# A change to a kernel

A Trainium2 kernel in Tile. Each change is traced through the code before it is run; then its result is given, and at the end why.

## The inputs

From the reference program:

~~~python
D_MODEL = 1024
BATCH = 1
SEQ = 512
DEPTH = 1
MEM_LEN = 256
CONV_CH = 512
CONV_GROUPS = 8
CONV_WIDTH = 3
MOBA_HEADS = 8
MOBA_HEAD_DIM = 64
MOBA_WIDTH = MOBA_HEADS * MOBA_HEAD_DIM
MOBA_BLOCK = 256
MOBA_TOPK = 3
MOBA_QCHUNK = 16
MEM_HEADS = 4
MEM_HEAD_DIM = 128
MEM_WIDTH = MEM_HEADS * MEM_HEAD_DIM
N_BRANCH = 3
IN_SPLITS = [CONV_CH, CONV_CH, CONV_CH, MOBA_WIDTH, MOBA_WIDTH, MOBA_WIDTH, MEM_WIDTH,
             D_MODEL, D_MODEL, D_MODEL]
IN_COLS = sum(IN_SPLITS)
D_FF = 2816
FFN_CONV_WIDTH = 3
EPS = 1e-6
kernel_name = "hybrid_gated_conv_moba_memxattn_block"
_drawn_inputs = setup_inputs
def setup_inputs(seed: int = 0) -> dict:
    key = jax.random.key(seed)
    ks = jax.random.split(key, 24)
    nrm = lambda k, shape, scale: jax.random.normal(k, shape, jnp.float32) * scale
    D = D_MODEL
    return {
        "x": nrm(ks[0], (BATCH, SEQ, D), 1.0),
        "mem": nrm(ks[1], (BATCH, MEM_LEN, D), 1.0),
        "g_mix": 1.0 + nrm(ks[2], (D,), 0.02),
        "w_in": nrm(ks[3], (D, IN_COLS), D ** -0.5),
        "b_gate": nrm(ks[4], (N_BRANCH * D,), 0.02),
        "conv_w": nrm(ks[5], (CONV_WIDTH, CONV_CH), CONV_WIDTH ** -0.5),
        "conv_b": nrm(ks[6], (CONV_CH,), 0.02),
        "moba_q_gain": 1.0 + nrm(ks[7], (MOBA_HEAD_DIM,), 0.02),
        "moba_k_gain": 1.0 + nrm(ks[8], (MOBA_HEAD_DIM,), 0.02),
        "g_mem": 1.0 + nrm(ks[9], (D,), 0.02),
        "w_mem_kv": nrm(ks[10], (D, 2 * MEM_WIDTH), D ** -0.5),
        "memq_gain": 1.0 + nrm(ks[11], (MEM_HEAD_DIM,), 0.02),
        "memk_gain": 1.0 + nrm(ks[12], (MEM_HEAD_DIM,), 0.02),
        "w_br_conv": nrm(ks[13], (CONV_CH, D), CONV_CH ** -0.5),
        "w_br_moba": nrm(ks[14], (MOBA_WIDTH, D), MOBA_WIDTH ** -0.5),
        "w_br_mem": nrm(ks[15], (MEM_WIDTH, D), MEM_WIDTH ** -0.5),
        "w_o": nrm(ks[16], (D, D), D ** -0.5),
        "g_ffn": 1.0 + nrm(ks[17], (D,), 0.02),
        "w_up": nrm(ks[18], (D, 2 * D_FF), D ** -0.5),
        "ffn_conv_w": nrm(ks[19], (FFN_CONV_WIDTH, D_FF), FFN_CONV_WIDTH ** -0.5),
        "ffn_conv_b": nrm(ks[20], (D_FF,), 0.02),
        "w_down": nrm(ks[21], (D_FF, D), D_FF ** -0.5),
    }
def setup_inputs(seed=0):
    import zlib
    import numpy as np
    out = dict(_drawn_inputs(seed))
    spreads = {}
    factors = {'g_mix': 2.931,
     'b_gate': 8.0,
     'conv_b': 21.052,
     'moba_q_gain': 25.127,
     'moba_k_gain': 30.624,
     'g_mem': 8.0,
     'memq_gain': 8.0,
     'memk_gain': 8.0,
     'g_ffn': 14.063,
     'ffn_conv_b': 19.57}
    for name, (base, spread) in spreads.items():
        noise = np.random.default_rng([zlib.crc32(name.encode()), seed]).standard_normal(out[name].shape)
        drawn = base * np.exp(spread * noise) if base else spread * noise
        out[name] = __import__('jax').numpy.asarray(drawn.astype(out[name].dtype))
    for name, factor in factors.items():
        out[name] = (out[name] * factor).astype(out[name].dtype)
    return out
~~~

## The kernel

This version passes the check below.

~~~python
from contextlib import ExitStack
import concourse.bass as bass
import concourse.bass_isa as bass_isa
import concourse.tile as tile
from concourse import mybir
from concourse._compat import with_exitstack
F32 = mybir.dt.float32
FR = mybir.dt.float32r
AF = mybir.ActivationFunctionType
ALU = mybir.AluOpType
RED = bass_isa.ReduceOp
P = 128
S = 512
D = 1024
KD = D // P
ML = 256
NF = 22
EPS = 1e-6
NEG = -3.0e38
VEC = {}
_c = 0
for _n, _w in (
    ("g_mix", 8), ("g_mem", 8), ("g_ffn", 8), ("b_gate", 24),
    ("conv_w", 12), ("conv_b", 4),
    ("q_gain", 1), ("k_gain", 1), ("mq_gain", 1), ("mk_gain", 1),
    ("f_w", 66), ("f_b", 22),
):
    VEC[_n] = (_c, _w)
    _c += _w
NVEC = _c
T_B, T_C, T_X, T_Q, T_K, T_V, T_QM, T_G = 0, 4, 8, 12, 16, 20, 24, 28
def weight_units():
    u = []
    def inner(m, c, nk):
        u.extend((m, k, c) for k in range(nk))
    def outer(m, cs, nk):
        u.extend((m, k, c) for k in range(nk) for c in cs)
    outer("w_in", range(T_QM, T_QM + 4), KD)
    for c in range(4):
        inner("w_mem_kv", c, KD)
    outer("w_mem_kv", range(4, 8), KD)
    for c in range(4):
        for t in (T_C, T_X, T_B):
            inner("w_in", t + c, KD)
    for p in range(2):
        inner("w_in", T_Q + p, KD)
        inner("w_in", T_K + p, KD)
    outer("w_in", range(T_V, T_V + 4), KD)
    for p in range(2, 4):
        inner("w_in", T_Q + p, KD)
        inner("w_in", T_K + p, KD)
    for g, m in ((0, "w_br_conv"), (2, "w_br_mem"), (1, "w_br_moba")):
        for j in range(8):
            inner("w_in", T_G + 8 * g + j, KD)
            inner(m, j, 4)
    outer("w_o", range(4), KD)
    for c in range(4, 8):
        inner("w_o", c, KD)
    outer("w_up", (0, NF, 1, NF + 1), KD)
    for f in range(2, NF):
        inner("w_up", f, KD)
        inner("w_up", NF + f, KD)
    outer("w_down", range(4), NF)
    for c in range(4, 8):
        inner("w_down", c, NF)
    return u
def piece_sizes(n):
    s = [4, 4]
    while sum(s) < n:
        s.append(min(8, n - sum(s)))
    return s
@with_exitstack
def layer_kernel(ctx: ExitStack, tc: tile.TileContext, xT, memT, vecs, ws, outT):
    nc = tc.nc
    units = weight_units()
    sizes = piece_sizes(len(units))
    cp = ctx.enter_context(tc.tile_pool(name="cp", bufs=1))
    wp = ctx.enter_context(tc.tile_pool(name="wp", bufs=3))
    tp = ctx.enter_context(tc.tile_pool(name="tp", bufs=8))
    ps = ctx.enter_context(tc.tile_pool(name="ps", bufs=1, space=bass.MemoryType.PSUM))
    n_names = [0]
    def nm(s):
        n_names[0] += 1
        return f"{s}_{n_names[0]}"
    def tmp(n=S, dt=F32):
        return tp.tile([P, n], dt, tag="tmp", name=nm("tmp"))
    PSB = {"acc": 4, "s": 3, "m": 1}
    def bank(tag="acc"):
        return ps.tile([P, 512], F32, tag=tag, name=nm(tag), bufs=PSB[tag])
    vec = cp.tile([P, NVEC], F32, name="vec")
    nc.scalar.dma_start(vec, vecs)
    def V(name, i=0):
        c = VEC[name][0] + i
        return vec[:, c : c + 1]
    eps = cp.tile([P, 1], F32, name="eps")
    nc.vector.memset(eps, EPS)
    ones_f = cp.tile([P, P], F32, name="ones_f")
    nc.gpsimd.memset(ones_f, 1.0)
    ones = cp.tile([P, P], FR, name="ones")
    nc.vector.tensor_copy(ones, ones_f)
    bones_f = cp.tile([P, P], F32, name="bones_f")
    nc.gpsimd.memset(bones_f, 0.0)
    nc.gpsimd.memset(bones_f[0:64, 0:64], 1.0)
    nc.gpsimd.memset(bones_f[64:128, 64:128], 1.0)
    bones = cp.tile([P, P], FR, name="bones")
    nc.vector.tensor_copy(bones, bones_f)
    sel = cp.tile([P, 2], F32, name="sel")
    nc.gpsimd.memset(sel, 0.0)
    nc.gpsimd.memset(sel[0:1, :], 1.0)
    st = {"u": 0, "piece": -1, "left": 0, "off": 0, "pos": 0, "raw": {}, "next": 0, "dram": 0}
    def load_piece():
        i = st["next"]
        if i >= len(sizes):
            return
        n = sizes[i]
        raw = wp.tile([P, 8 * P], F32, tag="raw", name=nm("raw"), bufs=3)
        d0 = st["dram"]
        nc.sync.dma_start(
            raw[:, : n * P], ws[d0 : d0 + n * P * P].rearrange("(p c) -> p c", p=P)
        )
        st["dram"] = d0 + n * P * P
        st["raw"][i] = raw
        st["next"] = i + 1
    def take(want, n=1):
        for i in range(n):
            assert units[st["u"] + i] == want[i], (units[st["u"] + i], want[i])
        if st["left"] == 0:
            st["piece"] += 1
            i = st["piece"]
            while st["next"] <= i:
                load_piece()
            m = sizes[i]
            raw = st["raw"].pop(i)
            hi = wp.tile([P, 8 * P], FR, tag="hi", name=nm("hi"), bufs=3)
            lo = wp.tile([P, 8 * P], FR, tag="lo", name=nm("lo"), bufs=3)
            nc.scalar.activation(hi[:, : m * P], raw[:, : m * P], AF.Copy)
            nc.vector.tensor_sub(
                lo[:, : m * P], raw[:, : m * P], hi[:, : m * P].bitcast(F32)
            )
            st["hl"] = (hi, lo)
            st["left"] = m
            st["off"] = 0
        assert st["left"] >= n
        hi, lo = st["hl"]
        o = st["off"] * P
        st["off"] += n
        st["left"] -= n
        st["u"] += n
        return hi[:, o : o + n * P], lo[:, o : o + n * P]
    def mm3(out, l, r, start, stop):
        nc.tensor.matmul(out, l[0], r[0], start=start, stop=False)
        nc.tensor.matmul(out, l[1], r[0], start=False, stop=False)
        nc.tensor.matmul(out, l[0], r[1], start=False, stop=stop)
    def split(dst, src, scale=None):
        hi, lo = dst
        if scale is None:
            nc.scalar.activation(hi, src, AF.Copy)
            nc.vector.tensor_sub(lo, src, hi.bitcast(F32))
        else:
            nc.scalar.activation(hi, src, AF.Copy, scale=scale)
            nc.vector.scalar_tensor_tensor(
                lo, src, scale, hi.bitcast(F32), op0=ALU.mult, op1=ALU.subtract
            )
    def proj_inner(mat, col, rhs, n=S, tag="acc"):
        out = bank(tag)
        nk = len(rhs)
        for k in range(nk):
            mm3(out[:, :n], take([(mat, k, col)]), rhs[k], k == 0, k == nk - 1)
        return out
    def proj_outer(mat, cols, rhs, tags, feed=None):
        outs = [bank(t) for t in tags]
        nk = len(rhs)
        for k in range(nk):
            if feed is not None:
                feed(k)
            for o, c in zip(outs, cols):
                mm3(o, take([(mat, k, c)]), rhs[k], k == 0, k == nk - 1)
        return outs
    def rsqrt_mean(out, ssum, d):
        n = out.shape[-1]
        s, h = tmp(), tmp()
        s, h = s[:, :n], h[:, :n]
        nc.scalar.activation(s, ssum, AF.Ln, bias=eps, scale=1.0 / d)
        nc.scalar.activation(s, s, AF.Exp, scale=-0.5)
        nc.vector.tensor_scalar(h, ssum, -0.5 / d, -0.5 * EPS, op0=ALU.mult, op1=ALU.add)
        nc.vector.tensor_mul(h, h, s)
        nc.vector.tensor_mul(h, h, s)
        nc.vector.scalar_tensor_tensor(out, h, 1.5, s, op0=ALU.add, op1=ALU.mult)
    def colsum(sq, w, n):
        hl = tmp(dt=FR)[:, :n], tmp(dt=FR)[:, :n]
        split(hl, sq)
        out = bank("m")
        nc.tensor.matmul(out[:, :n], w, hl[0], start=True, stop=False)
        nc.tensor.matmul(out[:, :n], w, hl[1], start=False, stop=True)
        return out[:, :n]
    def head_norm(acc, rb, gain, w, d, n=S):
        q = tmp()[:, :n]
        nc.vector.tensor_mul(q, acc, rb)
        sq = tmp()[:, :n]
        nc.scalar.activation(sq, q, AF.Square)
        ss = colsum(sq, w, n)
        rs = tmp()[:, :n]
        rsqrt_mean(rs, ss, d)
        nc.vector.scalar_tensor_tensor(q, q, gain, rs, op0=ALU.mult, op1=ALU.mult)
        return q
    def row_factors(cols, rb, nt):
        pt = bank("m")
        for t in range(nt):
            nc.tensor.matmul(
                pt[:, 2 * t : 2 * t + 2], rb[:, t * P : (t + 1) * P], sel,
                start=True, stop=True,
            )
        nc.vector.tensor_copy(cols, pt[:, : 2 * nt : 2])
    bg = []
    pace = {"rate": 0.0, "credit": 0.0}
    def tick(w=1.0):
        pace["credit"] += w * pace["rate"]
        while bg and pace["credit"] >= 1.0:
            bg.pop(0)()
            pace["credit"] -= 1.0
    def flush():
        while bg:
            bg.pop(0)()
    hp = ctx.enter_context(tc.tile_pool(name="hp", bufs=16))
    mp = ctx.enter_context(tc.tile_pool(name="mp", bufs=8))
    mid = ctx.enter_context(ExitStack())
    yp = mid.enter_context(tc.tile_pool(name="yp", bufs=8))
    att = mid.enter_context(ExitStack())
    vp = att.enter_context(tc.tile_pool(name="vp", bufs=8))
    sp = att.enter_context(tc.tile_pool(name="sp", bufs=2))
    hx = []
    ss_x = cp.tile([P, S], F32, name="ss_x")
    rb = cp.tile([P, S], F32, name="rb")
    rcol = cp.tile([P, 4], F32, name="rcol")
    ss_m = sp.tile([P, ML], F32, tag="mb", name="ss_m", bufs=2)
    rmb = cp.tile([P, ML], F32, name="rmb")
    rmcol = cp.tile([P, 2], F32, name="rmcol")
    def feed_x(k):
        xr = tmp()
        nc.gpsimd.dma_start(xr, xT[:, k, :])
        hl = (
            hp.tile([P, S], FR, tag="h", name=nm("h")),
            hp.tile([P, S], FR, tag="h", name=nm("h")),
        )
        split(hl, xr, V("g_mix", k))
        hx.append(hl)
        if k == 0:
            nc.scalar.activation(ss_x, xr, AF.Square)
        else:
            sq = tmp()
            nc.scalar.activation(sq, xr, AF.Square)
            nc.gpsimd.tensor_add(ss_x, ss_x, sq)
    class Lazy:
        def __len__(self):
            return KD
        def __getitem__(self, k):
            return hx[k]
    qm_acc = proj_outer(
        "w_in", range(T_QM, T_QM + 4), Lazy(), ["acc"] * 4, feed=feed_x
    )
    rsqrt_mean(rb, colsum(ss_x, ones, S), D)
    mh = []
    for k in range(KD):
        mr = tmp()[:, :ML]
        nc.gpsimd.dma_start(mr, memT[:, k, :])
        t = mp.tile([P, 2 * ML], FR, tag="mj", name=nm("mh"))
        hl = (t[:, :ML], t[:, ML:])
        split(hl, mr, V("g_mem", k))
        mh.append(hl)
        if k == 0:
            nc.scalar.activation(ss_m, mr, AF.Square)
        else:
            sq = tmp()[:, :ML]
            nc.scalar.activation(sq, mr, AF.Square)
            nc.gpsimd.tensor_add(ss_m, ss_m, sq)
    rsqrt_mean(rmb, colsum(ss_m, ones, ML), D)
    row_factors(rmcol, rmb, 2)
    row_factors(rcol, rb, 4)
    qm_n = []
    for i in range(4):
        q = yp.tile([P, S], F32, tag="yr", name=nm("qmn"), bufs=7)
        t = head_norm(qm_acc[i], rb, V("mq_gain"), ones, 128)
        nc.vector.tensor_copy(q, t)
        qm_n.append(q)
    km = []
    for i in range(4):
        acc = proj_inner("w_mem_kv", i, mh, n=ML, tag="s")
        t = vp.tile([P, 768], FR, tag="v", name=nm("km"))
        hl = (t[:, :ML], t[:, ML : 2 * ML])
        split(hl, head_norm(acc[:, :ML], rmb, V("mk_gain"), ones, 128, ML))
        km.append(hl)
    vm = []
    vacc = [bank("acc") for _ in range(2)]
    for k in range(KD):
        w = take([("w_mem_kv", k, 4 + c) for c in range(4)], 4)
        for t in range(2):
            l = tuple(a[:, t * P : (t + 1) * P] for a in mh[k])
            mm3(vacc[t], l, w, k == 0, k == KD - 1)
    for t in range(2):
        hl = tuple(
            vp.tile([P, 768], FR, tag="v", name=nm("vm"))[:, :S] for _ in range(2)
        )
        split(hl, vacc[t], rmcol[:, t : t + 1])
        vm.append(hl)
    y_mem = []
    mem_state = {}
    def mem_a(i):
        def run():
            qh = (
                sp.tile([P, S], FR, tag="st", name=nm("qmh"), bufs=8),
                sp.tile([P, S], FR, tag="st", name=nm("qml"), bufs=8),
            )
            split(qh, qm_n[i])
            sb = sp.tile([P, 1280], F32, tag="S", name=nm("S"), bufs=2)
            for t in range(2):
                acc = bank("s")
                l = tuple(a[:, t * P : (t + 1) * P] for a in km[i])
                mm3(acc, l, qh, True, True)
                nc.scalar.activation(sb[:, t * S : (t + 1) * S], acc, AF.Copy)
            mx = tmp()
            nc.vector.tensor_max(mx, sb[:, :S], sb[:, S : 2 * S])
            mb = sp.tile([P, S], F32, tag="mb", name=nm("mb"), bufs=2)
            nc.gpsimd.partition_all_reduce(mb, mx, P, RED.max)
            pr = []
            for t in range(2):
                a = sb[:, t * S : (t + 1) * S]
                nc.vector.tensor_sub(a, a, mb)
                nc.scalar.activation(a, a, AF.Exp, scale=128.0 ** -0.5)
                hl = tuple(
                    sp.tile([P, S], FR, tag=g, name=nm(g), bufs=3) for g in ("ph", "pl")
                )
                split(hl, a)
                pr.append(hl)
            nc.vector.tensor_add(mx, sb[:, :S], sb[:, S : 2 * S])
            nc.gpsimd.partition_all_reduce(mb, mx, P, RED.add)
            mem_state[i] = (pr, mb)
        return run
    def mem_b(i):
        def run():
            pr, lb = mem_state.pop(i)
            acc = bank("m")
            for t in range(2):
                l = tuple(a[:, i * P : (i + 1) * P] for a in vm[t])
                mm3(acc, l, pr[t], t == 0, t == 1)
            y = yp.tile([P, S], F32, tag="yr", name=nm("ymem"), bufs=7)
            nc.vector.reciprocal(lb, lb)
            nc.vector.tensor_mul(y, acc, lb)
            y_mem.append(y)
        return run
    bg += [mem_a(0), mem_a(1), mem_b(0), mem_a(2), mem_b(1), mem_a(3), mem_b(2), mem_b(3)]
    pace["rate"] = 0.75
    def conv3(u, w, b):
        t = tmp()
        nc.scalar.activation(t, u[:, 0:S], AF.Identity, bias=b, scale=w[0])
        nc.vector.scalar_tensor_tensor(t, u[:, 1 : S + 1], w[1], t, op0=ALU.mult, op1=ALU.add)
        nc.vector.scalar_tensor_tensor(t, u[:, 2 : S + 2], w[2], t, op0=ALU.mult, op1=ALU.add)
        return t
    y_conv = []
    for c in range(4):
        cc = tmp()
        acc = proj_inner("w_in", T_C + c, hx)
        nc.vector.tensor_mul(cc, acc, rb)
        tick()
        acc = proj_inner("w_in", T_X + c, hx)
        cx = tmp()
        nc.vector.tensor_mul(cx, acc, rb)
        u = tp.tile([P, S + 2], F32, tag="u", name=nm("u"), bufs=2)
        nc.gpsimd.memset(u[:, 0:2], 0.0)
        nc.vector.tensor_mul(u[:, 2 : S + 2], cc, cx)
        t = conv3(u, [V("conv_w", 4 * i + c) for i in range(3)], V("conv_b", c))
        tick()
        acc = proj_inner("w_in", T_B + c, hx)
        cb = tmp()
        nc.vector.tensor_mul(cb, acc, rb)
        nc.vector.tensor_mul(cb, cb, t)
        hl = tuple(yp.tile([P, S], FR, tag="yb", name=nm("yc"), bufs=8) for _ in range(2))
        split(hl, cb)
        y_conv.append(hl)
        tick()
    flush()
    stacks = {}
    def qk_pair(p):
        acc = proj_inner("w_in", T_Q + p, hx)
        tick()
        qn = head_norm(acc, rb, V("q_gain"), bones, 64)
        for j in range(2):
            a = qn[64 * j : 64 * j + 64, :]
            tiles = []
            for g in range(2):
                t = sp.tile([P, S], FR, tag="st", name=nm("q2"), bufs=8)
                tiles.append(t)
            own = slice(64 * j, 64 * j + 64)
            oth = slice(64 - 64 * j, 128 - 64 * j)
            nc.scalar.activation(tiles[0][own, :], a, AF.Copy)
            nc.vector.tensor_sub(tiles[1][own, :], a, tiles[0][own, :].bitcast(F32))
            for t in tiles:
                nc.sync.dma_start(t[oth, :].bitcast(F32), t[own, :].bitcast(F32))
            stacks[2 * p + j] = tiles
        acc = proj_inner("w_in", T_K + p, hx)
        tick()
        kn = head_norm(acc, rb, V("k_gain"), bones, 64)
        for j in range(2):
            a = kn[64 * j : 64 * j + 64, :]
            own = slice(64 * j, 64 * j + 64)
            oth = slice(64 - 64 * j, 128 - 64 * j)
            t = sp.tile([P, S], FR, tag="st", name=nm("k2"), bufs=8)
            nc.scalar.activation(t[own, :], a, AF.Copy)
            nc.vector.tensor_sub(t[oth, :], a, t[own, :].bitcast(F32))
            stacks[2 * p + j].append(t)
    vt = []
    def values():
        accs = [bank("acc") for _ in range(4)]
        for k in range(KD):
            w = take([("w_in", k, T_V + c) for c in range(4)], 4)
            for t in range(4):
                l = tuple(a[:, t * P : (t + 1) * P] for a in hx[k])
                mm3(accs[t], l, w, k == 0, k == KD - 1)
        for t in range(4):
            tiles = [vp.tile([P, 768], FR, tag="v", name=nm("v")) for _ in range(2)]
            vw = [a.rearrange("p (q b c) -> p q b c", q=4, b=3) for a in tiles]
            nc.vector.memset(vw[0][:, :, 1, :].bitcast(F32), 1.0)
            nc.vector.memset(vw[1][:, :, 1, :].bitcast(F32), 0.0)
            src = accs[t].rearrange("p (q j c) -> p q j c", q=4, j=2)
            for j in range(2):
                split(
                    tuple(a[:, :, 2 * j, :] for a in vw), src[:, :, j, :], rcol[:, t : t + 1]
                )
            vt.append(tiles)
    OFF = (0, 512, 896, 1152)
    m_state = {}
    pair_state = {}
    def moba_a(h):
        def run():
            q_hi, q_lo, k2 = stacks.pop(h)
            sb = sp.tile([P, 1280], F32, tag="S", name=nm("S"), bufs=2)
            for t in range(4):
                q0 = min(P * t, 256)
                n = S - q0
                acc = bank("s")
                l = k2[:, t * P : (t + 1) * P]
                nc.tensor.matmul(acc[:, :n], l, q_hi[:, q0:], start=True, stop=False)
                nc.tensor.matmul(acc[:, :n], l, q_lo[:, q0:], start=False, stop=True)
                w = S - P * t
                nc.scalar.activation(sb[:, OFF[t] : OFF[t] + w], acc[:, n - w : n], AF.Copy)
                dg = sb[:, OFF[t] : OFF[t] + P]
                nc.gpsimd.affine_select(
                    dg, dg, pattern=[[1, P]], compare_op=ALU.is_ge, fill=NEG,
                    base=0, channel_multiplier=-1,
                )
            mx = tmp()
            nc.vector.tensor_copy(mx[:, 0:P], sb[:, 0:P])
            nc.vector.tensor_max(mx[:, P:], sb[:, P:S], sb[:, OFF[1] : OFF[1] + 384])
            for t in (2, 3):
                c = slice(P * t, S)
                nc.vector.tensor_max(mx[:, c], mx[:, c], sb[:, OFF[t] : OFF[t] + S - P * t])
            mb = sp.tile([P, S], F32, tag="mb", name=nm("mb"), bufs=2)
            nc.gpsimd.partition_all_reduce(mb, mx, P, RED.max)
            pr = []
            for t in range(4):
                w = S - P * t
                q0 = min(P * t, 256)
                n = S - q0
                a = sb[:, OFF[t] : OFF[t] + w]
                nc.vector.tensor_sub(a, a, mb[:, P * t :])
                nc.scalar.activation(a, a, AF.Exp, scale=0.125)
                hl = tuple(
                    sp.tile([P, S], FR, tag=g, name=nm(g), bufs=3) for g in ("ph", "pl")
                )
                if w < n:
                    for b in hl:
                        nc.gpsimd.memset(b[:, : n - w].bitcast(F32), 0.0)
                split(tuple(b[:, n - w : n] for b in hl), a)
                pr.append((q0, n, hl))
            m_state[h] = pr
        return run
    def moba_b(h):
        def run():
            pr = m_state.pop(h)
            p, j = divmod(h, 2)
            acc = bank("m")
            for t in range(4):
                q0, n, hl = pr[t]
                c0 = 192 * p + 64 * j
                l = tuple(a[:, c0 : c0 + P] for a in vt[t])
                mm3(acc[:, q0:], l, tuple(b[:, :n] for b in hl), t == 0, t == 3)
            if j == 0:
                y = yp.tile([P, S], F32, tag="yr", name=nm("ym"), bufs=7)
                lt = tmp()
                pair_state[p] = (y, lt)
            y, lt = pair_state[p]
            own = slice(64 * j, 64 * j + 64)
            oth = slice(64 - 64 * j, 128 - 64 * j)
            nc.scalar.activation(y[own, :], acc[own, :], AF.Copy)
            nc.scalar.activation(lt[own, :], acc[oth, :], AF.Copy)
            if j == 1:
                nc.vector.reciprocal(lt, lt)
                nc.vector.tensor_mul(y, y, lt)
        return run
    qk_pair(0)
    qk_pair(1)
    values()
    bg += [moba_a(0), moba_a(1), moba_b(0), moba_a(2), moba_b(1), moba_a(3), moba_b(2)]
    pace["rate"] = 0.6
    qk_pair(2)
    qk_pair(3)
    for h in range(4, 8):
        bg += [moba_a(h), moba_b(h - 1)]
    bg += [moba_b(7)]
    merged = [None] * 8
    def branch(g, mat, y, last):
        for j in range(8):
            acc = proj_inner("w_in", T_G + 8 * g + j, hx)
            z = tmp()
            nc.vector.tensor_mul(z, acc, rb)
            nc.scalar.activation(z, z, AF.Sigmoid, bias=V("b_gate", 8 * g + j))
            tick()
            acc = proj_inner(mat, j, y)
            if merged[j] is None:
                merged[j] = mp.tile([P, S], F32, tag="mj", name=nm("mj"))
                nc.vector.tensor_mul(merged[j], z, acc)
            else:
                nc.vector.tensor_mul(z, z, acc)
                nc.vector.tensor_add(merged[j], merged[j], z)
            if last is not None:
                last(j)
            tick(0.5)
    def split_y(src):
        out = []
        for a in src:
            hl = tuple(yp.tile([P, S], FR, tag="yb", name=nm("yb"), bufs=8) for _ in range(2))
            split(hl, a)
            out.append(hl)
        return out
    pace["rate"] = 0.6
    branch(0, "w_br_conv", y_conv, None)
    branch(2, "w_br_mem", split_y(y_mem), None)
    flush()
    y_moba = split_y([pair_state[p][0] for p in range(4)])
    att.close()
    op = mid.enter_context(tc.tile_pool(name="op", bufs=16))
    mg = []
    def merged_done(j):
        hl = tuple(op.tile([P, S], FR, tag="mg", name=nm("mg")) for _ in range(2))
        split(hl, merged[j])
        mg.append(hl)
    branch(1, "w_br_moba", y_moba, merged_done)
    x2, h2 = [], []
    ss_2, r2b = ss_x, rb
    def residual(acc, k):
        xr = tmp()
        nc.gpsimd.dma_start(xr, xT[:, k, :])
        x = mp.tile([P, S], F32, tag="mj", name=nm("x2"))
        nc.vector.tensor_add(x, acc, xr)
        hl = tuple(hp.tile([P, S], FR, tag="h", name=nm("h2")) for _ in range(2))
        split(hl, x, V("g_ffn", k))
        x2.append(x)
        h2.append(hl)
        if k == 0:
            nc.scalar.activation(ss_2, x, AF.Square)
        else:
            sq = tmp()
            nc.scalar.activation(sq, x, AF.Square)
            nc.gpsimd.tensor_add(ss_2, ss_2, sq)
    for k, acc in enumerate(proj_outer("w_o", range(4), mg, ["acc"] * 4)):
        residual(acc, k)
    for c in range(4, 8):
        residual(proj_inner("w_o", c, mg, tag="s"), c)
    mid.close()
    fp = ctx.enter_context(tc.tile_pool(name="fp", bufs=2 * NF))
    mlp = []
    def ffn_a(acc, f):
        u = tp.tile([P, S + 2], F32, tag="u", name=nm("u"), bufs=2)
        nc.gpsimd.memset(u[:, 0:2], 0.0)
        nc.vector.tensor_mul(u[:, 2 : S + 2], acc, r2b)
        t = conv3(u, [V("f_w", NF * i + f) for i in range(3)], V("f_b", f))
        nc.scalar.activation(t, t, AF.Silu)
        return t
    def ffn_b(acc, t):
        b = tmp()
        nc.vector.tensor_mul(b, acc, r2b)
        nc.vector.tensor_mul(b, b, t)
        hl = tuple(fp.tile([P, S], FR, tag="m", name=nm("m")) for _ in range(2))
        split(hl, b)
        mlp.append(hl)
    accs = proj_outer("w_up", (0, NF, 1, NF + 1), h2, ["acc"] * 4)
    rsqrt_mean(r2b, colsum(ss_2, ones, S), D)
    for f in range(2):
        ffn_b(accs[2 * f + 1], ffn_a(accs[2 * f], f))
    for f in range(2, NF):
        t = ffn_a(proj_inner("w_up", f, h2, tag="s"), f)
        ffn_b(proj_inner("w_up", NF + f, h2, tag="s"), t)
    def finish(acc, c):
        o = tmp()
        nc.vector.tensor_add(o, acc, x2[c])
        nc.sync.dma_start(outT[c * P : (c + 1) * P, :], o)
    for c, acc in enumerate(proj_outer("w_down", range(4), mlp, ["acc"] * 4)):
        finish(acc, c)
    for c in range(4, 8):
        finish(proj_inner("w_down", c, mlp, tag="s"), c)
def kernel(**inputs):
    import numpy as np
    import concourse.bacc as bacc
    from concourse.bass_utils import run_bass_kernel_spmd
    a = {n: np.asarray(v) for n, v in inputs.items()}
    def chunks(v):
        return v.reshape(-1, P).T
    vec = np.concatenate(
        [
            chunks(a["g_mix"]), chunks(a["g_mem"]), chunks(a["g_ffn"]), chunks(a["b_gate"]),
            chunks(a["conv_w"].reshape(-1)), chunks(a["conv_b"]),
            np.tile(a["moba_q_gain"], 2)[:, None], np.tile(a["moba_k_gain"], 2)[:, None],
            a["memq_gain"][:, None], a["memk_gain"][:, None],
            chunks(a["ffn_conv_w"].reshape(-1)), chunks(a["ffn_conv_b"]),
        ],
        axis=1,
    )
    units = weight_units()
    ws = np.empty(len(units) * P * P, np.float32)
    pos = u = 0
    for n in piece_sizes(len(units)):
        dst = ws[pos : pos + n * P * P].reshape(P, n, P)
        for i in range(n):
            m, k, c = units[u + i]
            dst[:, i, :] = a[m][k * P : (k + 1) * P, c * P : (c + 1) * P]
        pos += n * P * P
        u += n
    def chan_major(v):
        return v[0].T.reshape(KD, P, -1).transpose(1, 0, 2)
    arrays = {
        "xT": chan_major(a["x"]), "memT": chan_major(a["mem"]), "vecs": vec, "ws": ws,
    }
    arrays = {n: np.ascontiguousarray(v) for n, v in arrays.items()}
    nc = bacc.Bacc("TRN2", target_bir_lowering=False, num_devices=1)
    args = [
        nc.dram_tensor(n, v.shape, mybir.dt.from_np(v.dtype), kind="ExternalInput").ap()
        for n, v in arrays.items()
    ]
    args.append(nc.dram_tensor("outT", (D, S), F32, kind="ExternalOutput").ap())
    with tile.TileContext(nc) as tc:
        layer_kernel(tc, *args)
    r = run_bass_kernel_spmd(nc, [arrays], core_ids=[0])
    return np.ascontiguousarray(r.results[0]["outT"].T)[None]
~~~

## The check

Each version is built for the chip and then run in the instruction-level simulator with its race detector on. The run must end, and the outputs must be finite and agree with the reference within bounds. A version can fail by a data race, a semaphore race, a deadlock, NaN or inf, wrong values, a read of memory that it has not written, or a refusal by the build. The simulator fills memory that was never written with NaN and refuses most reads of bytes that still belong to an earlier tile. Tile gives a tile its slot at its first write; tiles of one tag take their slots in the order in which the code first writes them, while other ready work may be reordered; a deadlock over slots is found when the kernel is built.

## Change 1, to the kernel above

~~~diff
--- before.py
+++ after.py
@@ -35,20 +35,14 @@
         u.extend((m, k, c) for k in range(nk))
     def outer(m, cs, nk):
         u.extend((m, k, c) for k in range(nk) for c in cs)
+    outer("w_mem_kv", range(4), KD)
+    outer("w_mem_kv", range(4, 8), KD)
     outer("w_in", range(T_QM, T_QM + 4), KD)
-    for c in range(4):
-        inner("w_mem_kv", c, KD)
-    outer("w_mem_kv", range(4, 8), KD)
-    for c in range(4):
-        for t in (T_C, T_X, T_B):
-            inner("w_in", t + c, KD)
-    for p in range(2):
-        inner("w_in", T_Q + p, KD)
-        inner("w_in", T_K + p, KD)
-    outer("w_in", range(T_V, T_V + 4), KD)
-    for p in range(2, 4):
-        inner("w_in", T_Q + p, KD)
-        inner("w_in", T_K + p, KD)
+    for p in range(4):
+        if p == 2:
+            outer("w_in", range(T_V, T_V + 4), KD)
+        for t in (T_Q, T_C, T_X, T_K, T_B):
+            inner("w_in", t + p, KD)
     for g, m in ((0, "w_br_conv"), (2, "w_br_mem"), (1, "w_br_moba")):
         for j in range(8):
             inner("w_in", T_G + 8 * g + j, KD)
@@ -65,7 +59,7 @@
         inner("w_down", c, NF)
     return u
 def piece_sizes(n):
-    s = [4, 4]
+    s = [4] * 8
     while sum(s) < n:
         s.append(min(8, n - sum(s)))
     return s
@@ -94,6 +88,10 @@
         return vec[:, c : c + 1]
     eps = cp.tile([P, 1], F32, name="eps")
     nc.vector.memset(eps, EPS)
+    c15 = cp.tile([P, 1], F32, name="c15")
+    nc.vector.memset(c15, 1.5)
+    half_b = cp.tile([P, 24], F32, name="half_b")
+    nc.vector.tensor_scalar_mul(half_b, vec[:, VEC["b_gate"][0] : VEC["b_gate"][0] + 24], 0.5)
     ones_f = cp.tile([P, P], F32, name="ones_f")
     nc.gpsimd.memset(ones_f, 1.0)
     ones = cp.tile([P, P], FR, name="ones")
@@ -127,16 +125,17 @@
         if st["left"] == 0:
             st["piece"] += 1
             i = st["piece"]
-            while st["next"] <= i:
-                load_piece()
             m = sizes[i]
-            raw = st["raw"].pop(i)
-            hi = wp.tile([P, 8 * P], FR, tag="hi", name=nm("hi"), bufs=3)
-            lo = wp.tile([P, 8 * P], FR, tag="lo", name=nm("lo"), bufs=3)
-            nc.scalar.activation(hi[:, : m * P], raw[:, : m * P], AF.Copy)
-            nc.vector.tensor_sub(
-                lo[:, : m * P], raw[:, : m * P], hi[:, : m * P].bitcast(F32)
-            )
+            with tc.high_priority():
+                while st["next"] <= i:
+                    load_piece()
+                raw = st["raw"].pop(i)
+                hi = wp.tile([P, 8 * P], FR, tag="hi", name=nm("hi"), bufs=3)
+                lo = wp.tile([P, 8 * P], FR, tag="lo", name=nm("lo"), bufs=3)
+                nc.scalar.activation(hi[:, : m * P], raw[:, : m * P], AF.Copy)
+                nc.vector.tensor_sub(
+                    lo[:, : m * P], raw[:, : m * P], hi[:, : m * P].bitcast(F32)
+                )
             st["hl"] = (hi, lo)
             st["left"] = m
             st["off"] = 0
@@ -176,16 +175,18 @@
             for o, c in zip(outs, cols):
                 mm3(o, take([(mat, k, c)]), rhs[k], k == 0, k == nk - 1)
         return outs
-    def rsqrt_mean(out, ssum, d):
-        n = out.shape[-1]
-        s, h = tmp(), tmp()
-        s, h = s[:, :n], h[:, :n]
+    def newton_parts(ssum, d):
+        n = ssum.shape[-1]
+        s, w = tmp()[:, :n], tmp()[:, :n]
         nc.scalar.activation(s, ssum, AF.Ln, bias=eps, scale=1.0 / d)
         nc.scalar.activation(s, s, AF.Exp, scale=-0.5)
-        nc.vector.tensor_scalar(h, ssum, -0.5 / d, -0.5 * EPS, op0=ALU.mult, op1=ALU.add)
-        nc.vector.tensor_mul(h, h, s)
-        nc.vector.tensor_mul(h, h, s)
-        nc.vector.scalar_tensor_tensor(out, h, 1.5, s, op0=ALU.add, op1=ALU.mult)
+        nc.scalar.activation(w, s, AF.Square)
+        nc.vector.scalar_tensor_tensor(w, ssum, d * EPS, w, op0=ALU.add, op1=ALU.mult)
+        nc.scalar.activation(w, w, AF.Identity, bias=c15, scale=-0.5 / d)
+        return s, w
+    def rsqrt_mean(out, ssum, d):
+        s, w = newton_parts(ssum, d)
+        nc.vector.tensor_mul(out, s, w)
     def colsum(sq, w, n):
         hl = tmp(dt=FR)[:, :n], tmp(dt=FR)[:, :n]
         split(hl, sq)
@@ -193,16 +194,13 @@
         nc.tensor.matmul(out[:, :n], w, hl[0], start=True, stop=False)
         nc.tensor.matmul(out[:, :n], w, hl[1], start=False, stop=True)
         return out[:, :n]
-    def head_norm(acc, rb, gain, w, d, n=S):
-        q = tmp()[:, :n]
-        nc.vector.tensor_mul(q, acc, rb)
+    def head_norm(out, q, gain, w, d):
+        n = q.shape[-1]
         sq = tmp()[:, :n]
         nc.scalar.activation(sq, q, AF.Square)
-        ss = colsum(sq, w, n)
-        rs = tmp()[:, :n]
-        rsqrt_mean(rs, ss, d)
-        nc.vector.scalar_tensor_tensor(q, q, gain, rs, op0=ALU.mult, op1=ALU.mult)
-        return q
+        s, f = newton_parts(colsum(sq, w, n), d)
+        nc.vector.scalar_tensor_tensor(out, q, gain, s, op0=ALU.mult, op1=ALU.mult)
+        nc.vector.tensor_mul(out, out, f)
     def row_factors(cols, rb, nt):
         pt = bank("m")
         for t in range(nt):
@@ -228,80 +226,86 @@
     att = mid.enter_context(ExitStack())
     vp = att.enter_context(tc.tile_pool(name="vp", bufs=8))
     sp = att.enter_context(tc.tile_pool(name="sp", bufs=2))
-    hx = []
-    ss_x = cp.tile([P, S], F32, name="ss_x")
-    rb = cp.tile([P, S], F32, name="rb")
-    rcol = cp.tile([P, 4], F32, name="rcol")
+    nc.scalar.preload_act_table_set("natural_log_exp_and_others")
     ss_m = sp.tile([P, ML], F32, tag="mb", name="ss_m", bufs=2)
-    rmb = cp.tile([P, ML], F32, name="rmb")
+    rmb = sp.tile([P, ML], F32, tag="mb", name="rmb", bufs=2)
     rmcol = cp.tile([P, 2], F32, name="rmcol")
-    def feed_x(k):
-        xr = tmp()
-        nc.gpsimd.dma_start(xr, xT[:, k, :])
-        hl = (
-            hp.tile([P, S], FR, tag="h", name=nm("h")),
-            hp.tile([P, S], FR, tag="h", name=nm("h")),
-        )
-        split(hl, xr, V("g_mix", k))
-        hx.append(hl)
-        if k == 0:
-            nc.scalar.activation(ss_x, xr, AF.Square)
-        else:
-            sq = tmp()
-            nc.scalar.activation(sq, xr, AF.Square)
-            nc.gpsimd.tensor_add(ss_x, ss_x, sq)
-    class Lazy:
-        def __len__(self):
-            return KD
-        def __getitem__(self, k):
-            return hx[k]
-    qm_acc = proj_outer(
-        "w_in", range(T_QM, T_QM + 4), Lazy(), ["acc"] * 4, feed=feed_x
-    )
-    rsqrt_mean(rb, colsum(ss_x, ones, S), D)
     mh = []
-    for k in range(KD):
-        mr = tmp()[:, :ML]
-        nc.gpsimd.dma_start(mr, memT[:, k, :])
-        t = mp.tile([P, 2 * ML], FR, tag="mj", name=nm("mh"))
+    def feed_mem(k):
+        if k % 2 == 0:
+            mr = tp.tile([P, 2, ML], F32, tag="tmp", name=nm("mr"))
+            nc.gpsimd.dma_start(mr, memT[:, k : k + 2, :])
+            st["mr"] = mr
+        m = st["mr"][:, k % 2, :]
+        t = yp.tile([P, 2 * ML], FR, tag="yb", name=nm("mh"), bufs=8)
         hl = (t[:, :ML], t[:, ML:])
-        split(hl, mr, V("g_mem", k))
+        split(hl, m, V("g_mem", k))
         mh.append(hl)
         if k == 0:
-            nc.scalar.activation(ss_m, mr, AF.Square)
+            nc.scalar.activation(ss_m, m, AF.Square)
         else:
             sq = tmp()[:, :ML]
-            nc.scalar.activation(sq, mr, AF.Square)
+            nc.scalar.activation(sq, m, AF.Square)
             nc.gpsimd.tensor_add(ss_m, ss_m, sq)
-    rsqrt_mean(rmb, colsum(ss_m, ones, ML), D)
-    row_factors(rmcol, rmb, 2)
-    row_factors(rcol, rb, 4)
-    qm_n = []
-    for i in range(4):
-        q = yp.tile([P, S], F32, tag="yr", name=nm("qmn"), bufs=7)
-        t = head_norm(qm_acc[i], rb, V("mq_gain"), ones, 128)
-        nc.vector.tensor_copy(q, t)
-        qm_n.append(q)
-    km = []
-    for i in range(4):
-        acc = proj_inner("w_mem_kv", i, mh, n=ML, tag="s")
-        t = vp.tile([P, 768], FR, tag="v", name=nm("km"))
-        hl = (t[:, :ML], t[:, ML : 2 * ML])
-        split(hl, head_norm(acc[:, :ML], rmb, V("mk_gain"), ones, 128, ML))
-        km.append(hl)
+    kacc = [bank("acc") for _ in range(4)]
+    for k in range(KD):
+        feed_mem(k)
+        for c in range(4):
+            mm3(kacc[c][:, :ML], take([("w_mem_kv", k, c)]), mh[k], k == 0, k == KD - 1)
+    xr = []
+    for k in range(0, KD, 2):
+        for i in range(2):
+            xr.append(mp.tile([P, S], F32, tag="mj", name=nm("xr")))
+            nc.gpsimd.dma_start(xr[k + i], xT[:, k + i, :])
     vm = []
-    vacc = [bank("acc") for _ in range(2)]
+    vacc = [bank("s") for _ in range(2)]
     for k in range(KD):
         w = take([("w_mem_kv", k, 4 + c) for c in range(4)], 4)
         for t in range(2):
             l = tuple(a[:, t * P : (t + 1) * P] for a in mh[k])
             mm3(vacc[t], l, w, k == 0, k == KD - 1)
+    ss_x, rb = tmp(), tmp()
+    for k in range(KD):
+        if k == 0:
+            nc.scalar.activation(ss_x, xr[k], AF.Square)
+        else:
+            sq = tmp()
+            nc.scalar.activation(sq, xr[k], AF.Square)
+            nc.gpsimd.tensor_add(ss_x, ss_x, sq)
+    rsqrt_mean(rb, colsum(ss_x, ones, S), D)
+    hx = []
+    for k in range(KD):
+        hl = (
+            hp.tile([P, S], FR, tag="h", name=nm("h")),
+            hp.tile([P, S], FR, tag="h", name=nm("h")),
+        )
+        nc.vector.scalar_tensor_tensor(
+            xr[k], xr[k], V("g_mix", k), rb, op0=ALU.mult, op1=ALU.mult
+        )
+        split(hl, xr[k])
+        hx.append(hl)
+    rsqrt_mean(rmb, colsum(ss_m, ones, ML), D)
+    row_factors(rmcol, rmb, 2)
     for t in range(2):
         hl = tuple(
             vp.tile([P, 768], FR, tag="v", name=nm("vm"))[:, :S] for _ in range(2)
         )
         split(hl, vacc[t], rmcol[:, t : t + 1])
         vm.append(hl)
+    km = []
+    for i in range(4):
+        t = vp.tile([P, 768], FR, tag="v", name=nm("km"))
+        hl = (t[:, :ML], t[:, ML : 2 * ML])
+        kk, kn = tmp()[:, :ML], tmp()[:, :ML]
+        nc.vector.tensor_mul(kk, kacc[i][:, :ML], rmb)
+        head_norm(kn, kk, V("mk_gain"), ones, 128)
+        split(hl, kn)
+        km.append(hl)
+    qm_n = []
+    for acc in proj_outer("w_in", range(T_QM, T_QM + 4), hx, ["acc"] * 4):
+        q = yp.tile([P, S], F32, tag="yr", name=nm("qmn"), bufs=7)
+        head_norm(q, acc, V("mq_gain"), ones, 128)
+        qm_n.append(q)
     y_mem = []
     mem_state = {}
     def mem_a(i):
@@ -347,8 +351,6 @@
             nc.vector.tensor_mul(y, acc, lb)
             y_mem.append(y)
         return run
-    bg += [mem_a(0), mem_a(1), mem_b(0), mem_a(2), mem_b(1), mem_a(3), mem_b(2), mem_b(3)]
-    pace["rate"] = 0.75
     def conv3(u, w, b):
         t = tmp()
         nc.scalar.activation(t, u[:, 0:S], AF.Identity, bias=b, scale=w[0])
@@ -356,56 +358,47 @@
         nc.vector.scalar_tensor_tensor(t, u[:, 2 : S + 2], w[2], t, op0=ALU.mult, op1=ALU.add)
         return t
     y_conv = []
-    for c in range(4):
+    conv_state = {}
+    def conv_c(c):
         cc = tmp()
-        acc = proj_inner("w_in", T_C + c, hx)
-        nc.vector.tensor_mul(cc, acc, rb)
-        tick()
+        nc.scalar.activation(cc, proj_inner("w_in", T_C + c, hx), AF.Copy)
+        conv_state["c"] = cc
+    def conv_x(c):
         acc = proj_inner("w_in", T_X + c, hx)
-        cx = tmp()
-        nc.vector.tensor_mul(cx, acc, rb)
         u = tp.tile([P, S + 2], F32, tag="u", name=nm("u"), bufs=2)
         nc.gpsimd.memset(u[:, 0:2], 0.0)
-        nc.vector.tensor_mul(u[:, 2 : S + 2], cc, cx)
-        t = conv3(u, [V("conv_w", 4 * i + c) for i in range(3)], V("conv_b", c))
-        tick()
-        acc = proj_inner("w_in", T_B + c, hx)
-        cb = tmp()
-        nc.vector.tensor_mul(cb, acc, rb)
-        nc.vector.tensor_mul(cb, cb, t)
+        nc.vector.tensor_mul(u[:, 2 : S + 2], acc, conv_state.pop("c"))
+        conv_state["t"] = conv3(u, [V("conv_w", 4 * i + c) for i in range(3)], V("conv_b", c))
+    def conv_b(c):
+        t = conv_state.pop("t")
+        nc.vector.tensor_mul(t, proj_inner("w_in", T_B + c, hx), t)
         hl = tuple(yp.tile([P, S], FR, tag="yb", name=nm("yc"), bufs=8) for _ in range(2))
-        split(hl, cb)
+        split(hl, t)
         y_conv.append(hl)
-        tick()
-    flush()
     stacks = {}
-    def qk_pair(p):
+    def halves(j):
+        return slice(64 * j, 64 * j + 64), slice(64 - 64 * j, 128 - 64 * j)
+    def q_pair(p):
         acc = proj_inner("w_in", T_Q + p, hx)
-        tick()
-        qn = head_norm(acc, rb, V("q_gain"), bones, 64)
+        qn = tmp()
+        head_norm(qn, acc, V("q_gain"), bones, 64)
         for j in range(2):
-            a = qn[64 * j : 64 * j + 64, :]
-            tiles = []
-            for g in range(2):
-                t = sp.tile([P, S], FR, tag="st", name=nm("q2"), bufs=8)
-                tiles.append(t)
-            own = slice(64 * j, 64 * j + 64)
-            oth = slice(64 - 64 * j, 128 - 64 * j)
-            nc.scalar.activation(tiles[0][own, :], a, AF.Copy)
-            nc.vector.tensor_sub(tiles[1][own, :], a, tiles[0][own, :].bitcast(F32))
+            own, oth = halves(j)
+            a = qn[own, :]
+            tiles = [sp.tile([P, S], FR, tag="st", name=nm("q2"), bufs=8) for _ in range(2)]
+            split(tuple(t[own, :] for t in tiles), a)
             for t in tiles:
                 nc.sync.dma_start(t[oth, :].bitcast(F32), t[own, :].bitcast(F32))
             stacks[2 * p + j] = tiles
+    def k_pair(p):
         acc = proj_inner("w_in", T_K + p, hx)
-        tick()
-        kn = head_norm(acc, rb, V("k_gain"), bones, 64)
+        kn = tmp()
+        head_norm(kn, acc, V("k_gain"), bones, 64)
         for j in range(2):
-            a = kn[64 * j : 64 * j + 64, :]
-            own = slice(64 * j, 64 * j + 64)
-            oth = slice(64 - 64 * j, 128 - 64 * j)
+            own, oth = halves(j)
             t = sp.tile([P, S], FR, tag="st", name=nm("k2"), bufs=8)
-            nc.scalar.activation(t[own, :], a, AF.Copy)
-            nc.vector.tensor_sub(t[oth, :], a, t[own, :].bitcast(F32))
+            nc.scalar.activation(t[own, :], kn[own, :], AF.Copy)
+            nc.vector.tensor_sub(t[oth, :], kn[own, :], t[own, :].bitcast(F32))
             stacks[2 * p + j].append(t)
     vt = []
     def values():
@@ -422,9 +415,7 @@
             nc.vector.memset(vw[1][:, :, 1, :].bitcast(F32), 0.0)
             src = accs[t].rearrange("p (q j c) -> p q j c", q=4, j=2)
             for j in range(2):
-                split(
-                    tuple(a[:, :, 2 * j, :] for a in vw), src[:, :, j, :], rcol[:, t : t + 1]
-                )
+                split(tuple(a[:, :, 2 * j, :] for a in vw), src[:, :, j, :])
             vt.append(tiles)
     OFF = (0, 512, 896, 1152)
     m_state = {}
@@ -496,30 +487,36 @@
                 nc.vector.reciprocal(lt, lt)
                 nc.vector.tensor_mul(y, y, lt)
         return run
-    qk_pair(0)
-    qk_pair(1)
-    values()
-    bg += [moba_a(0), moba_a(1), moba_b(0), moba_a(2), moba_b(1), moba_a(3), moba_b(2)]
-    pace["rate"] = 0.6
-    qk_pair(2)
-    qk_pair(3)
-    for h in range(4, 8):
-        bg += [moba_a(h), moba_b(h - 1)]
-    bg += [moba_b(7)]
+    bg += [mem_a(0), mem_a(1), mem_b(0), mem_a(2), mem_b(1), mem_a(3), mem_b(2), mem_b(3)]
+    pace["rate"] = 0.8
+    for p in range(4):
+        if p == 2:
+            flush()
+            values()
+            bg += [moba_a(0), moba_a(1), moba_b(0), moba_a(2), moba_b(1), moba_a(3), moba_b(2)]
+            for h in range(4, 8):
+                bg += [moba_a(h), moba_b(h - 1)]
+            bg += [moba_b(7)]
+            pace["rate"] = 0.5
+        for step in (q_pair, conv_c, conv_x, k_pair, conv_b):
+            step(p)
+            tick()
     merged = [None] * 8
     def branch(g, mat, y, last):
         for j in range(8):
             acc = proj_inner("w_in", T_G + 8 * g + j, hx)
             z = tmp()
-            nc.vector.tensor_mul(z, acc, rb)
-            nc.scalar.activation(z, z, AF.Sigmoid, bias=V("b_gate", 8 * g + j))
+            i = 8 * g + j
+            nc.scalar.activation(z, acc, AF.Tanh, bias=half_b[:, i : i + 1], scale=0.5)
             tick()
             acc = proj_inner(mat, j, y)
             if merged[j] is None:
                 merged[j] = mp.tile([P, S], F32, tag="mj", name=nm("mj"))
-                nc.vector.tensor_mul(merged[j], z, acc)
+                nc.vector.scalar_tensor_tensor(
+                    merged[j], z, 1.0, acc, op0=ALU.add, op1=ALU.mult
+                )
             else:
-                nc.vector.tensor_mul(z, z, acc)
+                nc.vector.scalar_tensor_tensor(z, z, 1.0, acc, op0=ALU.add, op1=ALU.mult)
                 nc.vector.tensor_add(merged[j], merged[j], z)
             if last is not None:
                 last(j)
@@ -531,7 +528,6 @@
             split(hl, a)
             out.append(hl)
         return out
-    pace["rate"] = 0.6
     branch(0, "w_br_conv", y_conv, None)
     branch(2, "w_br_mem", split_y(y_mem), None)
     flush()
@@ -541,11 +537,12 @@
     mg = []
     def merged_done(j):
         hl = tuple(op.tile([P, S], FR, tag="mg", name=nm("mg")) for _ in range(2))
-        split(hl, merged[j])
+        split(hl, merged[j], 0.5)
         mg.append(hl)
     branch(1, "w_br_moba", y_moba, merged_done)
     x2, h2 = [], []
-    ss_2, r2b = ss_x, rb
+    ss_2 = cp.tile([P, S], F32, name="ss_2")
+    r2b = cp.tile([P, S], F32, name="r2b")
     def residual(acc, k):
         xr = tmp()
         nc.gpsimd.dma_start(xr, xT[:, k, :])
~~~

### Trace

1. The diff, in order.
   - `weight_units`: kv columns first, then QM, then per `p` the order Q, C, X, K, B, with V before `p == 2`. `piece_sizes` starts with eight 4s.
   - New `c15` and `half_b` in `cp`.
   - `take` loads and splits under `tc.high_priority()`, tags raw/hi/lo.
   - `newton_parts`, `rsqrt_mean` and `head_norm` are rewritten, tag tmp.
   - Front end: `preload_act_table_set`; `rmb` moves to tag mb, `mh` to yb, `xr` to mj, `ss_x` and `rb` to tmp; `kacc` takes four acc banks and `vacc` two s banks; `rb` is folded into `hx`.
   - `conv_c/x/b`, `q_pair` and `k_pair` are separate steps. The memory background work now runs among them, with `flush()` only at `p == 2`.
   - Gates go through Tanh, with 0.5 in `merged_done`. `ss_2` and `r2b` are fresh cp tiles.

2. Weight order. The kv columns are 64 units, of which the first 32 fill eight pieces of 4; from there every piece is 8. `take(..., 4)` for kv 4..7 starts at unit 32, a piece start. QM ends at 96. Two rounds of 5·8 = 40 units end at 176, and (176 − 32)/8 = 18, so `values()` also starts on a piece. The tuple `(T_Q, T_C, T_X, T_K, T_B)` equals the step order, so the assert in `take` holds.

3. Newton arithmetic. `w = s²`, then `(ssum + d·EPS)·w`, then `1.5 − 0.5/d · w`. This is the old `1.5 + h` with h = −0.5(ssum/d + EPS)s². `c15` is memset before its first read. Each vector instruction takes one PSUM tensor: `ssum` with `w` in SBUF, and `acc` with `s` in SBUF. The Trainium skill's PSUM page allows at most one.

4. Gates. Sigmoid(v) = 0.5(1 + tanh(v/2)). `half_b` holds half the bias, `scale=0.5` halves `acc`, and `split(hl, merged[j], 0.5)` applies the factor once to the sum. The factor is exact.

5. Front end slots. mj: 8 `xr` tiles fill 8 slots and their last reader is `split(hl, xr[k])`, well before `merged`. yb: 8 `mh` tiles fill 8 slots and are last read by the `vacc` matmuls; `conv_b(0)` comes later. mb: `ss_m` and `rmb` take 2 slots; `mem_a(0)`'s `mb` reuses the one freed after `colsum(ss_m...)`. acc: `kacc` holds 4 banks until `kk`; QM then takes 4, and `km` needs only bank m. vp: `vm` 4 + `km` 4 = 8 of 8.

6. tmp for the x sum in the front end: `ss_x`, one or two `sq`, then the two colsum tiles, `s`, `w`, `rb`. `rb` is first written after `s` and `w`, and is read by later code only in the `hx` loop. At most about 7 are live of 8, and the `sq` tiles of this sum retire without waiting on a later tmp. No cycle there.

7. Tag st has `bufs=8`. Who takes from it, and when? `q_pair(p)` takes 4 and `k_pair(p)` 2, all released only by `moba_a` of heads 2p and 2p+1. `mem_a(i)` takes 2, released by its own score matmuls. The rate is 0.8. Ticks for p = 0:
   - after `q_pair(0)`: 0.8, nothing;
   - after `conv_c`: 1.6, `mem_a(0)`;
   - after `conv_x`: 1.4, `mem_a(1)`;
   - after `k_pair(0)`: 1.2, `mem_b(0)`;
   - after `conv_b`: about 1.0, `mem_a(2)` or nothing, by rounding.

   In the list `mem_a(3)` is the sixth item, so on either rounding it is emitted after `q_pair(1)`.

8. First writes of st in code order: q h0 (2), q h1 (2), mem_a(0) (2), mem_a(1) (2), k h0, k h1, possibly mem_a(2) (2), then q h2 (2), q h3 (2), and later mem_a(3) (2). With the memory tiles retired, p = 0 holds 4 + 2 = 6 slots. q h2 takes slots 7 and 8. q h3's hi tile is the ninth live stack tile and finds none.

9. Can anything free a slot? Heads 0 and 1 are released by the matmuls in `moba_a(0)` and `moba_a(1)`. These are appended only after `flush()` and `values()`, but ready work may be reordered, so could `moba_a(0)` move ahead? The old kernel also had 12 stack tiles against 8 slots and relied on that: all memory work was emitted before `qk_pair(0)`, so `moba_a(0)`'s first `bank("s")` and its `S` tile were next in their tags, and its inputs used only six early st tiles.

10. Now `moba_a(0)` writes `acc = bank("s")` behind `mem_a(3)`'s two `bank("s")` tiles, and its `sb` with tag `S` behind `mem_a(3)`'s `sb`. First writes within a tag keep code order. `mem_a(3)`'s first s write is `mm3(acc, l, qh, True, True)`, which reads `qh`. `qh` is two st tiles behind q h3 in tag st. The cycle:
    - q h3 hi waits for an st slot, from `moba_a(0)`;
    - `moba_a(0)`'s scores wait for `mem_a(3)`'s s tiles to be first written;
    - those wait for `qh` of `mem_a(3)`;
    - `qh` waits behind q h3 in st.

11. Does step 10 depend on rounding or timing? If `mem_a(2)` is also late, it joins behind q h3 with the same effect. Priority inside `take` touches only raw, hi and lo. The s tag having 3 banks does not help, since the obstacle is order, not count. `flush()` before `values()` merely places `mem_a(3)` earlier in code than `moba_a(0)`, which is what ties the knot.

12. Remaining places. `values()` needs 8 v slots and `flush()` precedes it, so v alone would be sound, though it too sits behind `mem_a(3)`'s use of `km[3]`. `split` in `q_pair` writes only `own` and the DMA fills `oth`, so all 128 partitions are written. cp loses 5120 bytes and gains 4096 plus about 100. `preload_act_table_set` and `tc.high_priority` bodies are not printed, so no finding rests on them.

13. Weighing. Arithmetic, layout and front-end lifetimes hold. The one fault is the slot cycle among st, s and S, present on every schedule that keeps first-write order within a tag: ten stack tiles and then `mem_a(3)`'s two, all before any release, against 8 slots. The forecast is a deadlock over slots, found when the kernel is built.

Verdict before the run: it deadlocks (chance of passing: 5 in 100).

### Result

The version deadlocked.

~~~text
DeadlockException: Deadlock detected!
Tile v_351_1556 (needed by I-1558, InstMemset from kernel.py::415) is waiting for a slot of tag 'v' of pool 'vp' (bufs=8); all of that tag's slots are held by km_137_577, v_348_1547, v_349_1548, v_350_1555, vm_106_497, vm_107_498, vm_108_501, vm_109_502.
Tile q2_283_1191 (needed by I-1193, InstActivation from kernel.py::156) is waiting for a slot of tag 'st' of pool 'sp' (bufs=8); all of that tag's slots are held by k2_249_1050, k2_250_1053, q2_201_851, q2_202_852, q2_203_857, q2_204_858, q2_281_1185, q2_282_1186.
Tile u_894_4434 (needed by I-4435, InstMemset from kernel.py::570) is waiting for a slot of tag 'u' of pool 'tp' (bufs=2); all of that tag's slots are held by u_395_1767, u_458_2071.
Tile hi_346_1519 (needed by I-1521, InstActivation from kernel.py::135) is waiting for a slot of tag 'hi' of pool 'wp' (bufs=3); all of that tag's slots are held by hi_337_1429, hi_340_1459, hi_343_1489.
Tile acc_335_1426 (needed by I-1442, InstMatmult from kernel.py::150) is waiting for a slot of tag 'acc' of pool 'ps' (bufs=4); all of that tag's slots are held by acc_309_1311, acc_332_1423, acc_333_1424, acc_334_1425.
Tile raw_392_1737 (needed by I-1738, InstDMACopy from kernel.py::116) is waiting for a slot of tag 'raw' of pool 'wp' (bufs=3); all of that tag's slots are held by raw_345_1517, raw_357_1580, raw_373_1643.
If the tiles on a line above must be live at the same time, raise bufs= for their tag or give some of them another tag.
  line 636, in kernel: with tile.TileContext(nc) as tc:
~~~

## Trying a fix

Step 10 found it: q2_283 is q h3's hi tile, and the eight st holders are the stacks of heads 0 and 1 plus q h2. km_137, which v_351 awaits, needs the same late mem_a(3). Its query tiles can leave tag st; the ph and pl slots need no extra space.

~~~diff
--- before.py
+++ after.py
@@ -312,6 +312,6 @@
         def run():
             qh = (
-                sp.tile([P, S], FR, tag="st", name=nm("qmh"), bufs=8),
-                sp.tile([P, S], FR, tag="st", name=nm("qml"), bufs=8),
+                sp.tile([P, S], FR, tag="ph", name=nm("qmh"), bufs=3),
+                sp.tile([P, S], FR, tag="pl", name=nm("qml"), bufs=3),
             )
             split(qh, qm_n[i])
~~~

Memory queries no longer queue behind q h3, so mem_a(3) can write its s and S tiles and moba_a(0) can free its stack. Each memory head now takes three tiles in ph and pl: the query tile retires after the scores, and earlier probabilities retire through mem_b. Space is unchanged. The remaining risk is tmp, where waiting qn and kn tiles share eight slots, or a value fault hidden until now. Chance of passing: 83 in 100.

The patched version passed the check.

The run confirms that the build no longer deadlocks and the outputs are within bounds; the patched version was not run on a chip. The patch cures the fault. From `mem_a(1)` on, query or probability tiles can wait for `ph` and `pl` slots that an earlier `mem_b` frees. Head 3's stack still waits for `moba_a(0)` in `st`, as before the change, so no other place needs mending.

## Why change 1 failed

The deciding rule is in the check's description: tiles of one tag take their slots in the order in which the code first writes them, while only other ready work may be reordered. So the work behind an early release cannot overtake an unwritten tile of a shared tag when it must itself first write a later tile of that tag. Before the change, the ticks in the conv loop put all memory work ahead of `qk_pair(0)`, so no memory tile stood between a stack tile and `moba_a(0)`.

On a chip. The build stops while the instructions are being ordered, so no program exists and nothing reaches a chip.

The trace in hindsight. The forecast of a deadlock was right. Steps 7 to 10 decided it: the tick count that places `mem_a(3)` after `q_pair(1)`, and the ninth stack tile. The patched version changes only the tag of the memory query tiles and passes, which bears out the link through `st` in step 10.

Step 11 is false where it says that `flush()` places `mem_a(3)` earlier in code than `moba_a(0)`. By the tick count `mem_a(3)` is already emitted at the eighth tick, after `conv_x(1)`, before `flush()` at `p == 2`, so the cycle does not rest on that call.

Step 12 has one false number: "cp loses 5120 bytes". The removed tiles are `ss_x` 2048, `rb` 2048, `rmb` 1024 and `rcol` 16 bytes per partition, so 5136; nothing depends on it. The arithmetic of steps 3 and 4 was not reached in the failing version; the patched version ran it, and its outputs agree with the reference.

To carry over. When background work is interleaved with a producer that holds slots of the same tag until later work, write out the first-write order of every shared tag and check that the work which releases those slots is not queued, in another tag, behind work still waiting for one of them.
